# A change to a kernel

A Trainium2 kernel in raw Bass. Each change is traced through the code before it is run; then its result is given, and at the end why.

## The inputs

From the reference program:

~~~python
D_MODEL = 1024
BATCH = 1
SEQ = 1024
DEPTH = 1
DEC_BATCH = 8
DEC_SEQ = 1
PAST_LEN = 1024
PAGE_SIZE = 128
N_META = 16
BLOCK = 128
FOX_HEADS = 8
FOX_DH = 64
FOX_W = FOX_HEADS * FOX_DH
GLA_HEADS = 4
GLA_DK = 64
GLA_DV = 128
GLA_K = GLA_HEADS * GLA_DK
GLA_V = GLA_HEADS * GLA_DV
GLA_RANK = 16
GLA_TAU = 16.0
D_FF = ((-(-8 * D_MODEL // 3) + 255) // 256) * 256
LN_EPS = 1e-5
NORM_EPS = 1e-6
NEG_INF = -1e30
ALPHA = (2.0 * DEPTH) ** 0.25
BETA = (8.0 * DEPTH) ** -0.25
IN_SPLITS = (FOX_W, FOX_W, FOX_W, FOX_HEADS, GLA_K, GLA_K, GLA_V, GLA_V, GLA_RANK, D_MODEL, D_MODEL)
N_IN = sum(IN_SPLITS)
kernel_name = 'fox_gla_hybrid_step'
_drawn_inputs = setup_inputs
def setup_inputs(seed: int = 0) -> dict:
    key = jax.random.key(seed)
    ks = jax.random.split(key, 24)
    n_pages = PAST_LEN // PAGE_SIZE
    n_used = DEC_BATCH * n_pages
    n_pool = n_used + max(1, n_used // 4)
    nrm = lambda k, shape, s: jax.random.normal(k, shape, jnp.float32) * s
    page_table = jax.random.permutation(ks[5], n_pool)[:n_used].reshape(DEC_BATCH, n_pages).astype(jnp.int32)
    return {
        'x_prompt': nrm(ks[0], (BATCH, SEQ, D_MODEL), 1.0),
        'x_sample': nrm(ks[1], (DEC_BATCH, DEC_SEQ, D_MODEL), 1.0),
        'cache_k': nrm(ks[2], (DEPTH, n_pool, PAGE_SIZE, FOX_HEADS, FOX_DH), 1.0),
        'cache_v': nrm(ks[3], (DEPTH, n_pool, PAGE_SIZE, FOX_HEADS, FOX_DH), 1.0),
        'cache_lf': jax.nn.log_sigmoid(nrm(ks[4], (DEPTH, n_pool, PAGE_SIZE, FOX_HEADS), 1.0)),
        'state_gla': nrm(ks[6], (DEPTH, DEC_BATCH, GLA_HEADS, GLA_DK, GLA_DV), 1.0),
        'page_table': page_table,
        'meta': nrm(ks[7], (N_META, D_MODEL), 1.0),
        'w_in': nrm(ks[8], (DEPTH, D_MODEL, N_IN), D_MODEL ** -0.5),
        'b_f': nrm(ks[9], (DEPTH, FOX_HEADS), 0.1),
        'w_a2': nrm(ks[10], (DEPTH, GLA_RANK, GLA_K), GLA_RANK ** -0.5),
        'b_a': nrm(ks[11], (DEPTH, GLA_K), 0.1),
        'gla_norm_g': 1.0 + nrm(ks[12], (DEPTH, GLA_DV), 0.1),
        'w_pa': nrm(ks[13], (DEPTH, FOX_W, D_MODEL), FOX_W ** -0.5),
        'w_pb': nrm(ks[14], (DEPTH, GLA_V, D_MODEL), GLA_V ** -0.5),
        'w_o': nrm(ks[15], (DEPTH, D_MODEL, D_MODEL), D_MODEL ** -0.5 * BETA),
        'ln1_g': 1.0 + nrm(ks[16], (DEPTH, D_MODEL), 0.1),
        'ln1_b': nrm(ks[17], (DEPTH, D_MODEL), 0.05),
        'w_gate': nrm(ks[18], (DEPTH, D_MODEL, D_FF), D_MODEL ** -0.5),
        'w_up': nrm(ks[19], (DEPTH, D_MODEL, D_FF), D_MODEL ** -0.5),
        'w_down': nrm(ks[20], (DEPTH, D_FF, D_MODEL), D_FF ** -0.5 * BETA),
        'ln2_g': 1.0 + nrm(ks[21], (DEPTH, D_MODEL), 0.1),
        'ln2_b': nrm(ks[22], (DEPTH, D_MODEL), 0.05),
    }
def setup_inputs(seed=0):
    import zlib
    import numpy as np
    out = dict(_drawn_inputs(seed))
    spreads = {}
    factors = {'gla_norm_g': 3.72}
    for name, (base, spread) in spreads.items():
        noise = np.random.default_rng([zlib.crc32(name.encode()), seed]).standard_normal(out[name].shape)
        drawn = base * np.exp(spread * noise) if base else spread * noise
        out[name] = jnp.asarray(drawn.astype(out[name].dtype))
    for name, factor in factors.items():
        out[name] = (out[name] * factor).astype(out[name].dtype)
    return out
~~~

## The kernel

This version passes the check below. Parts that the changes do not touch are left out, as marked.

~~~python
from contextlib import ExitStack
import numpy as np
import concourse.bass as bass
from concourse import mybir
F32 = mybir.dt.float32
F32R = mybir.dt.float32r
BF16 = mybir.dt.bfloat16
I32 = mybir.dt.int32
ALU = mybir.AluOpType
ACT = mybir.ActivationFunctionType
AX = mybir.AxisListType.X
P = 128
# ... lines 13 to 15 left out
TP = META + SEQ
# ... lines 17 to 21 left out
FH, DH = 8, 64
FW = FH * DH
# ... lines 24 to 64 left out
SEG = 384
SEGS = -(-TP // SEG)
PER_SEG = SEG // P
def steps_of_a_pair():
    out = []
    for s in range(SEGS):
        q0, q1 = SEG * s, min(SEG * (s + 1), TP)
# ... lines 72 to 76 left out
TILES = steps_of_a_pair()
# ... lines 78 to 88 left out
ST_BANKS, MIX_BANKS, ITEM_BANKS, RING_P = [3, 4], [2, 5], [0, 1], 2
# ... lines 90 to 92 left out
HALF_SLICE = 7
SLICE = 2 * HALF_SLICE
# ... lines 95 to 112 left out
ROUNDS_AT = {14: 0, 15: 1, 16: 2, 17: 3}
# ... lines 114 to 140 left out
OUT_UNITS = [(n, n, c) for n in range(8) for c in range(2)] + [(6, 6, 2), (7, 7, 2)] \
# ... lines 142 to 146 left out
def chunk_of(token):
    return next(c for c, (c0, cw) in enumerate(BODY) if token < c0 + cw)
GLA_COLUMNS = [O_RB + P * m for m in range(GH)] \
    + [c for i in range(2) for c in (O_QB + P * i, O_KB + P * i, O_VB + 2 * P * i, O_VB + 2 * P * i + P)]
SILU = ACT.Silu
KV_STORES = 4
def build(nc, IN, OUT):
    es = ExitStack()
    with es:
        sems = {}
        def sem(name):
            if name not in sems:
                sems[name] = es.enter_context(nc.semaphore(name))
            return sems[name]
        bank_full = [sem(f"bank_full{b}") for b in range(8)]
        bank_free = [sem(f"bank_free{b}") for b in range(8)]
        raw_loaded = [sem(f"raw_loaded{s}") for s in range(RING)]
        psum = es.enter_context(nc.psum_tensor("psum", [P, 8, 512], F32))
        top = [-(-nc.sbuf_base // 32) * 32]
        def size(shape, dt):
            n = int(np.prod(shape[1:])) * (2 if dt == BF16 else 4)
            return -(-n // 32) * 32
        def keep(name, shape, dt=F32):
            t = nc.alloc_sbuf_tensor_at(name, shape, dt, offset=top[0])
            top[0] += size(shape, dt)
            return t
        def region(offset, limit):
            at = [offset]
            def put(name, shape, dt=F32):
                t = nc.alloc_sbuf_tensor_at(name, shape, dt, offset=at[0])
                at[0] += size(shape, dt)
                assert at[0] <= offset + limit, (name, at[0] - offset, limit)
                return t
            return put
        RAW = top[0]
        raw = keep("raw", [P, RING, D])
        WH, WL = top[0], top[0] + size([P, RING, D], F32)
        wh, wl = keep("wh", [P, RING, D], F32R), keep("wl", [P, RING, D], F32R)
        xh = keep("xh", [P, KT, T], F32R)
        XL = top[0]
        xl = keep("xl", [P, KT, T], F32R)
# ... lines 188 to 194 stand in the diff
        bfc = keep("bfc", [FH, 1])
        bac = keep("bac", [P, 2])
        pages = keep("pages", [1, NB * NPAGE], I32)
        eps = keep("eps", [P, 2])
        OHB = top[0]
        oh = keep("oh", [P, 8, T], F32R)
        OLB = top[0]
        ol = keep("ol", [P, 8, T], F32R)
        R1 = top[0]
        R1N = (nc.sbuf_usable_end - R1) // 32 * 32
        HALF = 4 * T * 4
        WA = size([RANK, GK], F32)
        wa2 = nc.alloc_sbuf_tensor_at("wa2", [RANK, GK], F32, offset=R1 + R1N - WA)
        GATED = R1 + R1N - WA - HALF
        at_a = lambda: region(OHB + HALF, HALF)
        at_b = lambda: region(OLB + HALF, HALF)
        xstage = region(R1, R1N - WA)("xstage", [P, 8, D])
        xlast = at_a()("xlast", [TAIL + NB, D])
        a, b = at_a(), at_b()
        fz, fe, lfT = a("fz", [FH, T]), a("fe", [FH, T]), a("lfT", [FH, T])
        negc, lones = b("negc", [FH, TP]), b("lones", [FH, TP])
        alr_early = b("alr_early", [RANK, T])
        c = region(R1, GATED - R1)
        alrT = c("alrT", [RANK, T])
        qb, skv = c("qb", [P, FW]), c("skv", [32 + NB, FW])
        lfp = c("lfp", [P, NB, NPAGE, FH])
        sqT = c("sqT", [P, 4, NB])
# ... lines 222 to 228 stand in the diff
        qk_even, qk_odd = region(GATED, HALF), region(OHB, HALF)
        qk = [[put(f"{x}{e}", [P, T], F32R) for x in ("qh", "ql", "kh", "kl")]
              for e, put in enumerate((qk_even, qk_odd))]
        o32 = nc.alloc_sbuf_tensor_at("o32", [P, 4, T], F32, offset=OLB)
        a, b = at_a(), at_b()
        vx = [a(f"vx{e}", [P, NT, P]) for e in range(2)]
        of, rec = a("of", [P, 2, SEG]), a("rec", [P, SEG])
        low = a("low", [P, P])
        identb = a("identb", [P, P], BF16)
        later = a("later", [P, P], BF16)
        early = a("early", [P, P], BF16)
        cb, k_tok = b("cb", [P, 2, TP]), b("k_tok", [P, NT, P])
        svT, vmask = b("svT", [P, 4, NB]), b("vmask", [P, FH])
        den, spr, po, onum = b("den", [P, NB, FH]), b("spr", [P, NB, FH]), b("po", [P, 4, NB]), b("onum", [P, 4, NB])
        mx, mcol, dmx = b("mx", [P, NB, FH]), b("mcol", [64, 1]), b("dmx", [64, 64])
        dself, dslf, sself = b("dself", [NB, NB, FH]), b("dslf", [NB, NB, FH]), b("sself", [NB, FH])
        sbc, mbc, later_rows = b("sbc", [P, NB, FH]), b("mbc", [P, NB, FH]), b("later_rows", [P, P])
        sqr = nc.alloc_sbuf_tensor_at("sqr", [NB, FW], F32, offset=LFP - size([P, FW], F32) * 2)
        sq_stage = nc.alloc_sbuf_tensor_at("sq_stage", [NB, FW], F32, offset=OLB + 3 * T * 4)
        parts = [nc.alloc_sbuf_tensor_at(f"parts{x}", [P, 2, FW], F32, offset=o)
                 for x, o in enumerate([RAW + 4 * D, RAW + 8 * D, WH + 8 * D])]
        ss = nc.alloc_sbuf_tensor_at("ss", [P, NB, NPAGE, FH], F32, offset=WL + 8 * D)
        lfs = nc.alloc_sbuf_tensor_at("lfs", [P, NB, NPAGE, FH], F32, offset=WL + 8 * D + 2048)
        own_v = [nc.alloc_sbuf_tensor_at(f"own_v{x}", [P, FW], F32,
                                         offset=OLB + HALF + 2 * size([P, T], F32) + 2048 * x) for x in range(2)]
        gated = nc.alloc_sbuf_tensor_at("gated", [P, 4, T], F32, offset=GATED)
        a, b, c = at_a(), at_b(), region(R1 + size([P, T], F32), R1N - WA - HALF - size([P, T], F32))
        qe, ke, go = a("qe", [P, T]), a("ke", [P, T]), a("go", [P, 2, T])
        gx, gy = b("gx", [P, T]), b("gy", [P, T])
        gsq = nc.alloc_sbuf_tensor_at("gsq", [P, 2, T], F32, offset=OLB + HALF)
        sst = b("sst", [P, NB, P])
        gsc = b("gsc", [P, 2, 2, P])
        stt, kvs, stp = b("stt", [P, P]), b("kvs", [P, P]), c("stp", [P, 2, 2, P])
        vb_tok, ke_tok = c("vb_tok", [P, NT, 2 * P]), c("ke_tok", [P, NT, P])
        gvT = nc.alloc_sbuf_tensor_at("gvT", [P, T], F32, offset=OHB + HALF + 2 * size([P, T], F32))
        gl, eg, vs_tok = c("gl", [P, 3, NT]), c("eg", [P, NB]), b("vs_tok", [NB, 2 * P])
        c = region(R1, R1N)
# ... lines 266 to 285 left out
        def f(ap):
            return ap.bitcast(F32)
# ... lines 288 to 295 left out
        def _(sp):
# ... lines 297 to 416 left out
            for g in range(4 * STEPS):
# ... lines 418 to 442 left out
                if j == 3 and x in ROUNDS_AT:
                    for c in range(2 * ROUNDS_AT[x] + 3, 2 * ROUNDS_AT[x] + 5):
# ... lines 445 to 488 left out
                    halves(slot, [(dst[:, k, :], src[:, k, 512 * m:512 * m + 512]) for k in range(2)])
            sp.wait_ge(sem("y_copied"), NT)
            sp.dma_start(gbc[:, 0:1, :], IN["ln2_g"][0:1, :].partition_broadcast(P)).then_inc(sem("gb_loaded"), 16)
            sp.dma_start(gbc[:, 1:2, :], IN["ln2_b"][0:1, :].partition_broadcast(P)).then_inc(sem("gb_loaded"), 16)
            for i, (t0, w) in enumerate(Y_TILES):
                if i < POOL_SHIFTS:
                    sp.wait_ge(sem("y_shifted_pool"), i + 1)
                else:
                    sp.wait_ge(sem("y_shifted"), i + 1 - POOL_SHIFTS)
                dst = OUT["y_prompt"][0, t0 - META:t0 - META + P, :] if w == P else OUT["y_sample"][:, 0, :]
                sp.dma_start(dst, ytok[0:w, i, :]).then_inc(sem("y_stored"), 16)
            sp.wait_ge(sem("y_stored"), 16 * NT)
        @block.gpsimd
        def _(pool):
            pool.memset(raw[:, 0, :], 0.0).then_inc(sem("narrow_zeroed"), 1)
            made = sem("made")
            pool.memset(ident[:, :], 0.0).then_inc(made, 1)
            pool.memset(ones[:, :], 1.0).then_inc(made, 1)
            pool.memset(later[:, :], 0.0).then_inc(made, 1)
            pool.wait_ge(made, 3)
            pool.affine_select(out=ident[:, :], in_=ident[:, :], compare_op=ALU.not_equal, fill=1.0, base=0,
                               pattern=[[-1, P]], channel_multiplier=1).then_inc(sem("ident_ready"), 1)
            pool.wait_ge(sem("ident_ready"), 1)
            pool.affine_select(out=tri[:, :], in_=ones[:, :], compare_op=ALU.is_ge, fill=0.0, base=0,
                               pattern=[[1, P]], channel_multiplier=-1).then_inc(made, 1)
            pool.wait_ge(made, 4)
            pool.affine_select(out=low[:, :], in_=ones[:, :], compare_op=ALU.is_gt, fill=0.0, base=0,
                               pattern=[[-1, P]], channel_multiplier=1).then_inc(made, 1)
            pool.wait_ge(made, 5)
            pool.tensor_copy(identb[:, :], ident[:, :]).then_inc(made, 1)
            pool.wait_ge(made, 6)
            pool.tensor_copy(early[:, :], later[:, :]).then_inc(made, 1)
            pool.wait_ge(made, 7)
            pool.affine_select(out=later[:, :], in_=later[:, :], compare_op=ALU.is_ge, fill=NEG, base=0,
                               pattern=[[-1, P]], channel_multiplier=1).then_inc(made, 1)
            pool.wait_ge(made, 8)
            pool.affine_select(out=early[:, :], in_=early[:, :], compare_op=ALU.is_ge, fill=NEG, base=0,
                               pattern=[[1, P]], channel_multiplier=-1).then_inc(made, 1)
# ... lines 527 to 535 stand in the diff
                pool.wait_ge(raw_loaded[s if p is None or not isinstance(p, int) else raw_of(p)], 32 * use)
                if last is not None:
                    pool.wait_ge(sem("panel_used"), last + 1)
                if isinstance(p, int) and slot_of(p) == 2 and p == 26:
                    pool.wait_ge(sem("round"), ROUNDS)
                apart(pool)
                r = raw_of(p) if isinstance(p, int) else s
                pool.tensor_copy(wh[:, s, :], raw[:, r, :]).then_inc(sem("panel_high"), 1)
                pool.wait_ge(sem("panel_high"), p + 1)
                pool.tensor_tensor(wl[:, s, :], raw[:, r, :], f(wh[:, s, :]), ALU.subtract)\
                    .then_inc(sem("panel_split"), 1)
            for p in range(27):
                split(slot_of(p), raw_use(p), p, last_in(slot_of, p))
            with pool.Fori(27 // RING, PANELS // RING) as i:
                for s in range(RING):
                    split(s, i + raw_use(27 + s) - 27 // RING, RING * i + s, RING * i + s - RING)
            pool.wait_ge(sem("gb_loaded"), 32)
            for i, (t0, w) in enumerate(Y_TILES[:NT - 1]):
                pool.wait_ge(sem("y_centred"), i + 1)
                pool.tensor_tensor(ytok[0:w, i, :], ytok[0:w, i, :], gbc[0:w, 0, :], ALU.mult)\
                    .then_inc(sem("y_gained"), 1)
                if i < POOL_SHIFTS:
                    pool.wait_ge(sem("y_gained"), i + 1)
                    pool.tensor_tensor(ytok[0:w, i, :], ytok[0:w, i, :], gbc[0:w, 1, :], ALU.add)\
                        .then_inc(sem("y_shifted_pool"), 1)
        @block.tensor
        def _(pe):
            B = Banks()
            mm = nc.tensor.matmul
            def take(b):
                if isinstance(B.before(b), int) and B.before(b) == 0:
                    return
                pe.wait_ge(bank_free[b], B.before(b))
            def give(b, ins):
                ins.then_inc(bank_full[b], 1)
                B.use(b)
            def settled(b):
                pe.wait_ge(bank_free[b], B.before(b))
# ... lines 574 to 634 left out
            def turn(parts, banks, extra):
                for g, b in enumerate(banks):
                    take(b)
                    for t in range(4 * g, min(4 * g + 4, NT)):
                        w = width(t)
                        last = turned(psum[0:w, b, (t - 4 * g) * P:(t - 4 * g + 1) * P], parts,
                                      slice(t * P, t * P + w))
                    if g == 2:
                        for m, e in enumerate(extra):
                            last = turned(psum[0:NB, b, (m + 1) * P:(m + 2) * P], e, slice(TP, T))
# ... lines 645 to 679 left out
            def prepare(p):
                qh, ql, kh, kl = qk[p % 2]
                for u, (kind, g) in enumerate(UNITS):
# ... lines 683 to 694 left out
                    parts_ = (kh, kl) if kind == "kt" else (vT,)
                    take(b)
                    for t in range(4 * g, min(4 * g + 4, NT)):
                        w = width(t)
                        last = turned(psum[0:w, b, (t - 4 * g) * P:(t - 4 * g + 1) * P], parts_,
                                      slice(t * P, t * P + w))
# ... lines 701 to 704 left out
                    if g == 2:
                        last = turned(psum[0:NB, b, P:2 * P], parts_, slice(TP, T))
# ... lines 707 to 714 left out
            def scores(p, i, n, rows_before):
                qh, _, kh, _ = qk[p % 2]
# ... lines 717 to 724 left out
                diagonal = d0 < 512
                for h, b in enumerate(ITEM_BANKS):
                    rows = slice(DH * h, DH * h + DH)
                    last = mm(psum[0:nq, b, 0:c1 - c0], qh[rows, i * P:i * P + nq], kh[rows, c0:c1],
                              start=True, stop=not diagonal)
                if diagonal:
                    for b in ITEM_BANKS:
                        last = mm(psum[0:nq, b, d0:d0 + nq], identb[0:nq, 0:nq], later[0:nq, 0:nq],
                                  start=False, stop=True)
                last.then_inc(sem("scores_full"), 1)
            def rows_of(p, s, pieces_before):
                items_free(pieces_before, SEGS * p + s)
                pe.wait_ge(sem("max_split"), SEGS * p + s + 1)
                for h, b in enumerate(ITEM_BANKS):
                    for q in range(PER_SEG):
                        i = PER_SEG * s + q
                        nq = width(i)
                        last = mm(psum[0:2, b, q * P:q * P + nq], nms[0:nq, h, i, :], identr[0:nq, 0:nq],
                                  start=True, stop=True)
                last.then_inc(sem("rows_full"), 1)
            done = {"pieces": 0, "rows": 0}
            def maxima_at(j, x, place):
                for p, (i, n) in events_at(j, x, place):
                    if i == "r":
                        rows_of(p, n, done["pieces"])
                        done["rows"] += 1
                    else:
                        scores(p, i, n, done["rows"])
                        done["pieces"] += 1
            def tile_scores(g):
                j, x = divmod(g, STEPS)
                s, t, c0, n, first, _ = TILES[x]
                qh, ql, kh, kl = qk[j % 2]
                w, off, par = width(t), c0 % SEG, (SEGS * j + s) % 2
                if g > 0:
                    pe.wait_ge(sem("probs_ready"), 2 * g)
                if first:
# ... lines 762 to 780 stand in the diff
                s, t, c0, n, first, end = TILES[x]
                w, off = width(t), c0 % SEG
                if x == 0:
                    n6, n7 = unit_uses(j, len(UNITS))
                    pe.wait_ge(bank_free[6], n6)
                    pe.wait_ge(bank_free[7], n7)
                if first and SEGS * j + s > 0:
                    pe.wait_ge(sem("o_copied"), 2 * (SEGS * j + s))
                pe.wait_ge(sem("probs_ready"), 2 * (g + 1))
                for part, b in enumerate(MIX_BANKS):
                    for h in range(2):
                        cols = slice(DH * h, DH * h + DH)
                        left = vx[j % 2][0:w, t, cols] if part == 0 else ones[0:w, cols]
                        last = mm(psum[cols, b, off:off + n], left, pt[0:w, g % RING_P, h, 0:n], start=first,
                                  stop=end)
                last.then_inc(sem("mixed_in"), 1)
            for b in range(6):
                settled(b)
            filler = prepare(0)
            flat = lambda t: t[:, :, :, :].rearrange("q b p h -> q (b p h)")
            def sample_sums(u):
                b = (u + 1) % 2
                items_free(len(PIECES) * 4, SEGS * 4)
                if u > 2:
                    pe.wait_ge(sem("sums_read"), u - 2)
                if u == 1:
                    pe.wait_ge(sem("dself_ready"), 2)
                    last = mm(psum[:, b, 0:64], ones[0:NB, :], dself[:, :, :].rearrange("a b h -> a (b h)"),
                              start=True, stop=True)
                elif u == 2:
                    pe.wait_ge(sem("lfs_ready"), 1)
                    pe.wait_ge(sem("lf_loaded"), 16 * NB * NPAGE)
                    mm(bank(b), ones[:, :], flat(lfs), start=True, stop=False)
                    mm(bank(b), later_rows[:, :], flat(lfp), start=False, stop=False)
                    last = mm(psum[:, b, :].rearrange("q (b p h) -> q b p h", b=NB, p=NPAGE), ones[0:NB, :],
                              dslf[:, :, :].unsqueeze(2).to_broadcast([NB, NB, NPAGE, FH]), start=False, stop=True)
                elif u == 3:
                    pe.wait_ge(sem("mx_ready"), 1)
                    last = nc.tensor.transpose(psum[0:64, b, 0:P], mx[:, :, :].rearrange("q b h -> q (b h)"),
                                               ident[:, :])
                elif u == 4:
                    pe.wait_ge(sem("dmx_ready"), 1)
                    last = mm(psum[:, b, 0:64], ones[0:64, :], dmx[:, :], start=True, stop=True)
                else:
                    pe.wait_ge(sem("sprobs_ready"), 2)
                    last = mm(bank(b), ones[:, :], flat(ss), start=True, stop=True)
                last.then_inc(sem("sums_full"), 1)
            def value_round(r):
                n, half = divmod(r, 2)
                b = value_bank(n)
                for c in (2 * r, 2 * r + 1):
                    pe.wait_ge(sem(f"values_loaded{c % 3}"), 32 * (c // 3 + 1))
                if half == 0:
                    if n < 2:
                        pe.wait_ge(sem("sums_read"), 4 + n)
                    else:
                        pe.wait_ge(sem("po_ready"), n - 1)
                for q in range(4):
                    last = mm(psum[32 * q:32 * q + FH, b, :], ss[:, n, 4 * half + q, :],
                              parts[(2 * r + q // 2) % 3][:, q % 2, :], start=(half == 0), stop=(half == 1))
                last.then_inc(sem("round"), 1)
            def sample_outputs(n):
                b = value_bank(n)
                pe.wait_ge(sem("own_ready"), n + 1)
                for m in range(4):
# ... lines 846 to 851 stand in the diff
                    filler = prepare(j + 1) if j < 3 else gate_chunks()
                if g == -3:
                    turn_sample_queries()
                if g == 0:
                    pe.wait_ge(sem("sq_staged"), 1)
# ... lines 857 to 874 stand in the diff
            def gate_logits(i, banks):
                pe.wait_ge(sem("params_loaded"), 16 * 7)
                pe.wait_ge(sem("alr_loaded"), 16)
                for c, (c0, cw) in enumerate(CHUNKS):
                    take(banks[c])
                    last = mm(psum[:, banks[c], 0:cw], wa2[:, i * P:(i + 1) * P], alrT[:, c0:c0 + cw], start=True,
                              stop=True)
                    give(banks[c], last)
            def whole(panel, c, name):
                for _ in chunk(panel, slot_of(panel), c, FRONT[name][c]):
                    pass
            G0 = PAN_GLA + GH
            whole(G0 - 1, 0, "gate")
            gate_logits(0, FRONT["logits"])
            whole(G0 - 1, 1, "gate")
            value_round(4)
            sample_outputs(1)
            whole(G0 - 1, 2, "gate")
            value_round(5)
            whole(G0, 0, "q")
            value_round(6)
            sample_outputs(2)
            whole(G0, 1, "q")
            value_round(7)
            whole(G0, 2, "q")
            value_round(8)
            sample_outputs(3)
            whole(G0 + 1, 0, "k")
            value_round(9)
            whole(G0 + 1, 1, "k")
            value_round(10)
            sample_outputs(4)
            whole(G0 + 1, 2, "k")
            value_round(11)
            whole(G0 + 2, 0, "v0")
            value_round(12)
            sample_outputs(5)
            whole(G0 + 2, 1, "v0")
            value_round(13)
            whole(G0 + 2, 2, "v0")
            value_round(14)
# ... lines 916 to 919 left out
            value_round(15)
# ... lines 921 to 931 left out
            for i in range(2):
# ... lines 933 to 958 left out
                def within(c):
                    n, b = width(c), 2 * (c % 2)
                    cols = slice(c * P, c * P + n)
# ... lines 962 to 964 left out
                    for h in range(2):
                        rows = slice(64 * h, 64 * h + 64)
# ... lines 967 to 994 left out
                for h in range(2):
                    rows = slice(64 * h, 64 * h + 64)
# ... lines 997 to 1018 left out
            def unit(slot, b, c, x, begins=False, half=None):
# ... lines 1020 to 1022 left out
                for k in range(8):
                    first = mm(out, wt(wh, slot, k), x[0][:, k, c0:c0 + cw], start=(k == 0), stop=False)
                    if begins and k == 0:
# ... lines 1026 to 1044 left out
            for x, (n, m, c) in enumerate(OUT_UNITS):
# ... lines 1046 to 1050 left out
                unit((PAN_O + n) % RING, x % 6, c, (oh, ol), begins=(c == 0 and n < 7) or (c == 2 and n >= 7),
# ... lines 1052 to 1074 left out
            for q in range(3):
                pe.wait_ge(sem("panel_split"), p + q + 1)
                for c in range(2):
                    if q == 0:
                        pe.wait_ge(sem("x1_split"), 2 * c + 1)
                    unit(q, (A3, B3)[q % 2][c], c, (xh, xl), begins=(q == 0 and c == 0),
# ... lines 1081 to 1084 left out
            for q in range(3):
                unit(q, (A3, B3)[q % 2][2], 2, (xh, xl), begins=(q > 0),
# ... lines 1087 to 1120 left out
            for i, (t0, w) in enumerate(Y_TILES):
# ... lines 1122 to 1124 left out
                for m in range(2):
                    slot, out = (4 + m) % RING, psum[0:w, 2 * (i % 4) + m, :]
                    for k in range(2):
                        high, low_ = hh[:, k, t0:t0 + w], hl[:, k, t0:t0 + w]
                        part = slice(k * 512, (k + 1) * 512)
# ... lines 1130 to 1134 left out
        def _(act):
# ... lines 1136 to 1180 left out
            def unit(p, u):
# ... lines 1182 to 1184 left out
                qh, ql, kh, kl = qk[p % 2]
                if kind in "qk":
                    filled(b)
                    if p == 0 and (kind, g) == ("q", 2):
                        do(sqT[:, 0, :], psum[:, b, TP - c0:T - c0], ACT.Copy, scale=DH ** -0.5)\
                            .then_inc(sem("sq_copied"), 1)
                    do((qh if kind == "q" else kh)[:, c0:c0 + cw], psum[:, b, 0:cw], ACT.Copy,
                       scale=DH ** -0.5 if kind == "q" else 1.0).then_inc(sem("qk_high"), 1)
                    B.use(b)
                    if p == 0 and g == 2:
                        for m in (() if kind == "q" else (1, 2, 3)):
                            act.wait_ge(sem("sq_full"), 3)
                            do(sqT[:, m, :], psum[:, 5, NB * m:NB * m + NB], ACT.Copy, scale=DH ** -0.5)\
# ... lines 1198 to 1224 left out
            def row_copy(p, s):
                act.wait_ge(sem("rows_full"), SEGS * p + s + 1)
                n, par = min(SEG, TP - SEG * s), (SEGS * p + s) % 2
                for h, b in enumerate(ITEM_BANKS):
                    do(nmT[DH * h:DH * h + 2, par, 0:n], psum[0:2, b, 0:n], ACT.Copy)\
# ... lines 1230 to 1234 left out
            def probabilities(g):
                j, x = divmod(g, STEPS)
                s, t, c0, n, _, _ = TILES[x]
# ... lines 1238 to 1241 left out
                for h, b in enumerate(ST_BANKS):
                    do(pt[0:w, g % RING_P, h, 0:n], psum[0:w, b, 0:n], ACT.Exp,
                       bias=negc_tok[0:w, t, 2 * j + h:2 * j + h + 1]).then_inc(sem("probs_ready"), 1)
            def mix_copy(j, s):
                n = min(SEG, TP - SEG * s)
# ... lines 1247 to 1319 left out
            def values_turned(v, banks):
                for g, b in enumerate(banks):
                    filled(b)
                    cols = slice(v * P, (v + 1) * P)
# ... lines 1324 to 1358 left out
            for i in range(2):
# ... lines 1360 to 1386 left out
                for hh_ in range(2):
                    rows = slice(64 * hh_, 64 * hh_ + 64)
# ... lines 1389 to 1391 left out
                for hh_ in range(2):
                    rows = slice(64 * hh_, 64 * hh_ + 64)
# ... lines 1394 to 1442 left out
            def root(c):
                c0, cw = BODY[c]
                b = next(b for kind, d, b in NORM_SUMS if (kind, d) == ("square", c))
# ... lines 1446 to 1528 left out
                if i > 0:
                    w = Y_TILES[i - 1][1]
                    act.wait_ge(sem("y_scales"), i)
                    do(ytok[0:w, i - 1, :], ytok[0:w, i - 1, :], ACT.Identity, scale=ysd[0:w, i - 1:i],
                       bias=yms[0:w, i - 1:i]).then_inc(sem("y_centred"), 1)
            act.wait_ge(sem("lf_stored"), 48)
            act.wait_ge(sem("skv_stored"), 32)
        @block.vector
        def _(dve):
            B = Banks()
            ve = nc.vector
            def filled(b):
                dve.wait_ge(bank_full[b], B.after(b))
            def read(b, ins):
                ins.then_inc(bank_free[b], 1)
                B.use(b)
            def settled(b):
                dve.wait_ge(bank_free[b], B.before(b))
            def skip(banks):
                for b in banks:
                    B.use(b)
            chain = [0]
            def link(ins):
                chain[0] += 1
                ins.then_inc(sem("dve_steps"), 1)
                dve.wait_ge(sem("dve_steps"), chain[0])
            for n in range(2 * NT):
                t, g, b = n // 2, n % 2, XT_BANKS[n]
                rows = P if t < 8 else TAIL + NB
                dve.wait_ge(sem("xh_ready"), n + 1)
                src = bank(b).rearrange("p (k c) -> p k c", k=4)[:, :, 0:rows]
                cols = slice(t * P, t * P + rows)
                read(b, ve.tensor_tensor(xl[:, 4 * g:4 * g + 4, cols], src, f(xh[:, 4 * g:4 * g + 4, cols]),
                                         ALU.subtract))
            skip(A3)
            link(ve.memset(lones[:, :], 1.0))
            for b in range(8):
# ... lines 1566 to 1571 stand in the diff
            ve.tensor_tensor(lfT[:, :], lfT[:, :], fe[:, :], ALU.subtract).then_inc(sem("lf_ready"), 1)
            dve.wait_ge(sem("lf_ready"), 1)
            ve.tensor_tensor_scan(negc[:, :], lones[:, :], lfT[:, 0:TP], 0.0, ALU.mult, ALU.subtract)\
                .then_inc(sem("negc_ready"), 1)
            filled(3)
            ve.tensor_copy(slf[:, :], psum[0:NB, 3, NT * FH:(NT + 1) * FH]).then_inc(sem("slf_ready"), 1)
            link(ve.tensor_copy(lf_tok[0:TAIL, 8, :], psum[0:TAIL, 3, 8 * FH:9 * FH]))
            read(3, ve.tensor_copy(lf_tok[:, 0:8, :], psum[:, 3, 0:8 * FH].rearrange("p (t h) -> p t h", h=FH)))
            filled(4)
            link(ve.memset(negc_tok[:, 8, :], 0.0))
            link(ve.tensor_copy(negc_tok[0:TAIL, 8, :], psum[0:TAIL, 4, 8 * FH:9 * FH]))
            read(4, ve.tensor_copy(negc_tok[:, 0:8, :], psum[:, 4, 0:8 * FH].rearrange("p (t h) -> p t h", h=FH)))
            settled(4)
            dve.sem_inc(sem("negc_turned"), 1)
            def unit(p, u):
                kind, g = UNITS[u]
                b = unit_bank(len(UNITS) * p + u)
                c0, cw = CHUNKS[g]
                qh, ql, kh, kl = qk[p % 2]
                if kind in "qk":
                    high, lower = (qh, ql) if kind == "q" else (kh, kl)
                    filled(b)
                    dve.wait_ge(sem("qk_high"), 6 * p + u + 1)
                    read(b, ve.scalar_tensor_tensor(
                        out=lower[:, c0:c0 + cw], in0=psum[:, b, 0:cw], scalar=DH ** -0.5 if kind == "q" else 1.0,
                        in1=f(high[:, c0:c0 + cw]), op0=ALU.mult, op1=ALU.subtract))
                elif kind == "kt":
                    if g == 0:
                        if p > 0:
                            dve.wait_ge(sem("kv_stored"), KV_STORES * 16 * p)
                        else:
                            dve.wait_ge(sem("alr_stored"), 16)
                    filled(b)
                    if g < 2:
                        ins = ve.tensor_copy(k_tok[:, 4 * g:4 * g + 4, :],
                                             bank(b).rearrange("p (t c) -> p t c", t=4))
                    else:
# ... lines 1609 to 1626 left out
            def max_split(p, s):
                i0 = PER_SEG * s
                blocks = slice(i0, i0 + PER_SEG)
# ... lines 1630 to 1632 left out
                for n in range(1, s + 1):
                    link(ve.tensor_tensor(whole, whole, nmax[:, :, n, blocks], ALU.min))
                if p > 0:
                    dve.wait_ge(sem("rows_full"), SEGS * (p - 1) + s + 1)
                link(ve.tensor_copy(nms[:, :, blocks, 0], whole))
# ... lines 1638 to 1645 left out
            def outputs(j, s):
                n = min(SEG, TP - SEG * s)
                dve.wait_ge(sem("o_copied"), 2 * (SEGS * j + s + 1))
                link(ve.reciprocal(rec[:, 0:n], of[:, 1, 0:n]))
                ve.tensor_tensor(o32[:, j, SEG * s:SEG * s + n], of[:, 0, 0:n], rec[:, 0:n], ALU.mult)\
                    .then_inc(sem("o_read"), 1)
            def keys_part(c):
# ... lines 1653 to 1656 left out
                link(ve.tensor_tensor(k, k, qb[:, :].unsqueeze(1).to_broadcast([P, 2, FW]), ALU.mult))
                ve.tensor_reduce(ss[:, n, 2 * q:2 * q + 2, :], k.rearrange("q p (h d) -> q p h d", d=DH), AX, ALU.add)\
                    .then_inc(sem("keys_used"), 1)
            def diagonal(out, src):
                return ve.tensor_tensor(out[:, :, :], src[:, :].unsqueeze(1).to_broadcast([NB, NB, FH]),
                                        ident[0:NB, 0:NB].unsqueeze(2).to_broadcast([NB, NB, FH]), ALU.mult)
            def forget_sums():
                dve.wait_ge(sem("lf_loaded"), 16 * NB * NPAGE)
                link(ve.tensor_copy(later_rows[:, :], low[:, :]))
                link(ve.memset(vmask[:, :], 0.0))
                for q in range(4):
                    link(ve.tensor_copy(vmask[32 * q:32 * q + FH, :], ident[0:FH, 0:FH]))
                link(ve.memset(lfs[:, :, :, :], 0.0))
                for p in reversed(range(NPAGE - 1)):
                    link(ve.tensor_tensor(lfs[:, :, p, :], lfs[:, :, p + 1, :], lfp[:, :, p + 1, :], ALU.add))
                ve.sem_inc(sem("lfs_ready"), 1)
            def own_scores():
                dve.wait_ge(sem("stok"), 4)
                dve.wait_ge(sem("sqr_loaded"), 16)
                link(ve.tensor_tensor(sqr[:, :], sqr[:, :], skv[0:NB, :], ALU.mult))
                link(ve.tensor_reduce(sself[:, :], sqr[:, :].rearrange("b (h d) -> b h d", d=DH), AX, ALU.add))
                diagonal(dself, sself).then_inc(sem("dself_ready"), 1)
                diagonal(dslf, slf).then_inc(sem("dself_ready"), 1)
            def sums(u):
# ... lines 1681 to 1685 left out
                elif u == 2:
# ... lines 1687 to 1689 left out
                    link(ve.tensor_reduce(mx[:, :, :], ss[:, :, :, :].rearrange("q b p h -> q b h p"), AX, ALU.max))
# ... lines 1691 to 1705 left out
                else:
# ... lines 1707 to 1709 left out
                    link(ve.tensor_tensor(den[:, :, :], den[:, :, :], spr[:, :, :], ALU.add))
                    link(ve.reciprocal(den[:, :, :], den[:, :, :]))
            def own(n):
# ... lines 1713 to 1718 left out
                ve.tensor_tensor(own_v[n % 2][:, :].rearrange("q (g d) -> q g d", d=DH),
                                 bank(b).rearrange("q (g d) -> q g d", d=DH),
                                 vmask[:, :].unsqueeze(2).to_broadcast([P, FH, DH]), ALU.mult)\
# ... lines 1722 to 1754 left out
            def logits(i, banks):
# ... lines 1756 to 1766 left out
                for c in range(NT):
                    cols = slice(c * P, c * P + width(c))
                    link(ve.tensor_tensor_scan(gy[:, cols], ones[:, 0:width(c)], gx[:, cols], 0.0,
                                               ALU.mult, ALU.add))
            def decay_rows(i):
                full = gy[:, 0:8 * P].rearrange("p (c t) -> p c t", t=P)
                link(ve.tensor_copy(gl[:, 0, 0:8], full[:, :, P - 1]))
                link(ve.tensor_copy(gl[:, 0, 8:9], gy[:, TP - 1:TP]))
                link(ve.tensor_copy(gl[:, 2, 0:8], full[:, :, P // 2 - 1]))
                link(ve.tensor_copy(gl[:, 2, 8:9], gy[:, 8 * P + TAIL // 2 - 1:8 * P + TAIL // 2]))
# ... lines 1777 to 1783 left out
                link(ve.memset(gx[:, TP:T], 1.0))
                link(ve.memset(gy[:, TP:T], 1.0))
# ... lines 1786 to 1797 left out
            link(ve.memset(stp[:, :, :, :], 0.0))
# ... lines 1799 to 1825 left out
            for hh_ in range(2):
                rows = slice(64 * hh_, 64 * hh_ + 64)
# ... lines 1828 to 1830 left out
                link(ve.tensor_tensor(o, mine, svT[rows, :, :], ALU.mult))
                link(ve.tensor_tensor(o, po[rows, :, :], o, ALU.add))
                link(ve.tensor_tensor(o, o, dd, ALU.mult))
            link(ve.tensor_copy(oh[:, 0:4, TP:T], onum[:, :, :]))
            ve.tensor_tensor(ol[:, 0:4, TP:T], onum[:, :, :], f(oh[:, 0:4, TP:T]), ALU.subtract)\
                .then_inc(sem("samples_done"), 1)
            for i in range(2):
# ... lines 1838 to 1846 left out
                link(ve.tensor_tensor(sst[:, :, :], sst[:, :, :],
                                      eg[:, :].unsqueeze(2).to_broadcast([P, NB, P]), ALU.mult))
                for m in range(4):
                    b = G_VB[m]
                    filled(b)
                    for q in range(2):
                        n = 2 * m + q
                        for h in range(2):
                            rows = slice(64 * h, 64 * h + 64)
                            ins = ve.scalar_tensor_tensor(
# ... lines 1857 to 1867 left out
                for c in range(NT):
                    n, par, b = width(c), c % 2, 2 * (c % 2)
                    filled(b)
                    if c >= 2:
                        dve.wait_ge(bank_full[4 + par], B.before(4 + par))
                    read(b, ve.tensor_tensor(gsc[0:n, par, :, 0:n],
                                             psum[0:n, b:b + 2, 0:n],
                                             tri[0:n, 0:n].unsqueeze(1).to_broadcast([n, 2, n]), ALU.mult))
                    filled(6 + par)
                    for h in range(2):
                        rows = slice(64 * h, 64 * h + 64)
                        ins = ve.tensor_scalar(kvs[rows, :], psum[rows, 6 + par, h * P:(h + 1) * P],
                                               gl[rows, 1, c:c + 1], None, ALU.mult)
                        if h == 1:
                            read(6 + par, ins)
                        else:
                            ins.then_inc(sem("kvs_half"), 1)
                    settled(6 + par)
# ... lines 1886 to 1888 left out
                    else:
                        ins = ve.scalar_tensor_tensor(out=stt[:, :], in0=stt[:, :], scalar=gl[:, 0, c:c + 1],
# ... lines 1891 to 1895 left out
                    if c < NT - 1:
                        if c > 0:
                            dve.wait_ge(bank_full[4 + (c - 1) % 2], B.before(4 + (c - 1) % 2))
                        for h in range(2):
                            rows = slice(64 * h, 64 * h + 64)
# ... lines 1901 to 1907 left out
                for h in range(2):
                    dve.wait_ge(sem("root_ready"), 2 * i + h + 1)
                    link(ve.tensor_tensor(go[:, h, :], go[:, h, :], gsq[:, h, :], ALU.mult))
# ... lines 1911 to 1939 left out
            for c, (c0, cw) in enumerate(BODY):
                for q in range(2):
                    dve.wait_ge(sem("mixed_high"), 2 * c + q + 1)
                    four = slice(4 * q, 4 * q + 4)
# ... lines 1944 to 1947 left out
            def residual(x):
                _, m, c = OUT_UNITS[x]
                c0, cw = BODY[c]
                b, cols = x % 6, slice(c0, c0 + cw)
# ... lines 1952 to 1961 left out
                else:
                    dve.wait_ge(sem("ysum_part"), added[c])
                    ins = ve.tensor_tensor(ysum[:, cols], ysum[:, cols], y, ALU.add)
                if all(d != c for _, _, d in OUT_UNITS[x + 1:]):
# ... lines 1966 to 1986 left out
            def normalise(c):
# ... lines 1988 to 1990 left out
                link(ve.reciprocal(r, r))
# ... lines 1992 to 1995 left out
            def lows(c, q):
                c0, cw = BODY[c]
                four = slice(4 * q, 4 * q + 4)
# ... lines 1999 to 2068 left out
            def moments(i):
# ... lines 2070 to 2079 left out
                link(ins)
                ve.bn_aggr(out=ymv[0:w, i, :], in_=ystat[0:w, i, :]).then_inc(sem("y_moments"), 1)
            def scales(i):
                w = Y_TILES[i][1]
                dve.wait_ge(sem("y_deviation"), i + 1)
                link(ve.reciprocal(ysd[0:w, i:i + 1], ysd[0:w, i:i + 1]))
# ... lines 2086 to 2088 left out
            def shift(i):
                w = Y_TILES[i][1]
                y = ytok[0:w, i, :]
                if i == NT - 1:
                    dve.wait_ge(sem("y_centred"), NT)
                    link(ve.tensor_tensor(y, y, gbc[0:w, 0, :], ALU.mult))
# ... lines 2095 to 2105 left out
_OUTS = [("y_prompt", (1, SEQ, D)), ("y_sample", (NB, 1, D)),
         ("k_prompt", (1, 1, TP, FH, DH)), ("v_prompt", (1, 1, TP, FH, DH)), ("lf_prompt", (1, 1, TP, FH)),
         ("gla_prompt", (1, 1, GH, GDK, GDV)),
         ("k_sample", (1, NB, 1, FH, DH)), ("v_sample", (1, NB, 1, FH, DH)), ("lf_sample", (1, NB, 1, FH)),
         ("gla_sample", (1, NB, GH, GDK, GDV))]
def kernel(**inputs):
# ... lines 2112 to 2116 left out
    for name in inputs:
        a = _np.ascontiguousarray(inputs[name])
        arrays[f"in_{name}"] = a
        ins[name] = nc.dram_tensor(f"in_{name}", a.shape, mybir.dt.from_np(a.dtype), kind="ExternalInput").ap()
# ... lines 2121 to 2124 left out
    return tuple(r.results[0][f"out_{name}"] for name, _ in _OUTS)
~~~

## The check

Each version is built for the chip and then run in the instruction-level simulator with its race detector on. The run must end, and the outputs must be finite and agree with the reference within bounds. A version can fail by a data race, a semaphore race, a deadlock, NaN or inf, wrong values, a read of memory that it has not written, or a refusal by the build. The simulator fills memory that was never written with NaN and refuses most reads of bytes that still belong to an earlier tile. The race detector takes semaphore waits and drains, with what follows from them, as order. Queue order serves between TensorE's matmuls and transposes, except in the row-tile case below; on another engine it does not order a compute instruction's write after an earlier compute instruction's read, whatever the distance. It also counts as data races, when nothing orders them, two engines on one PSUM bank and 32-partition quadrant, reads included; two matmuls from different row tiles of one tiling mode into one bank and quadrant; and two Pool instructions in which different Q7 cores both read or both write the same 16 partitions, the cores being counted from each operand's start partition. A wait on an engine's compute instruction covers its earlier compute instructions. Most reads of SBUF or PSUM bytes last written under another tensor's name are refused, padding included.

## Change 1, to the kernel above

~~~diff
--- before.py
+++ after.py
@@ -188,7 +188,7 @@
         ident = keep("ident", [P, P])
         identr = keep("identr", [P, P], F32R)
         ones = keep("ones", [P, P])
-        onesr = keep("onesr", [DH + 2, P], F32R)
+        onesr = keep("onesr", [P, P], F32R)
         tri = keep("tri", [P, P])
         lnp = keep("lnp", [P, 4, KT])
         gng = keep("gng", [P, 1])
@@ -222,7 +222,7 @@
         slf = c("slf", [NB, FH])
         LFP = R1 + size([P, T], F32) + 2 * size([P, FW], F32)
         pt = c("pt", [P, RING_P, 2, SEG])
-        nmT = c("nmT", [DH + 2, 2, SEG], F32R)
+        nmT = c("nmT", [P, 2, SEG], F32R)
         nmax, nms = c("nmax", [P, 2, 3, NT]), c("nms", [P, 2, NT, 2], F32R)
         negc_tok, lf_tok = c("negc_tok", [P, NT, FH]), c("lf_tok", [P, NT, FH])
         vT = nc.alloc_sbuf_tensor_at("vT", [P, T], F32, offset=R1)
@@ -527,9 +527,11 @@
             pool.wait_ge(made, 9)
             pool.tensor_copy(identr[:, :], ident[:, :]).then_inc(made, 1)
             pool.wait_ge(made, 10)
+            pool.memset(onesr[:, :], 0.0).then_inc(made, 1)
+            pool.wait_ge(made, 11)
             pool.tensor_copy(onesr[0:2, :], ones[0:2, :]).then_inc(made, 1)
             pool.tensor_copy(onesr[DH:DH + 2, :], ones[DH:DH + 2, :]).then_inc(made, 1)
-            pool.wait_ge(made, 12)
+            pool.wait_ge(made, 13)
             pool.memset(eps[:, 0:1], 1e-6).then_inc(made, 1)
             pool.memset(eps[:, 1:2], 1e-5).then_inc(sem("consts_ready"), 1)
             def split(s, use, p, last):
@@ -762,19 +764,18 @@
                     pe.wait_ge(sem("rows_ready"), 2 * (SEGS * j + s + 1))
                 keys, queries = slice(P * t, P * t + w), slice(c0, c0 + n)
                 diagonal = c0 == P * t
-                for a, b_, start in ((kh, qh, True), (kh, ql, False), (kl, qh, False)):
-                    for h, b in enumerate(ST_BANKS):
-                        rows = slice(DH * h, DH * h + DH)
-                        mm(psum[0:w, b, 0:n], a[rows, keys], b_[rows, queries], start=start, stop=False)
-                for h, b in enumerate(ST_BANKS):
-                    rows = slice(DH * h, DH * h + 2)
-                    last = mm(psum[0:w, b, 0:n], onesr[rows, 0:w], nmT[rows, par, off:off + n], start=False,
-                              stop=not diagonal)
                 if diagonal:
                     m = min(P, n)
                     for b in ST_BANKS:
-                        last = mm(psum[0:w, b, 0:m], identb[0:w, 0:w], early[0:w, 0:m], start=False,
-                                  stop=True)
+                        mm(psum[0:w, b, 0:m], identb[0:w, 0:w], early[0:w, 0:m], start=True, stop=False)
+                for a, b_, begins in ((kh, qh, not diagonal), (kh, ql, False), (kl, qh, False)):
+                    for h, b in enumerate(ST_BANKS):
+                        rows = slice(DH * h, DH * h + DH)
+                        mm(psum[0:w, b, 0:n], a[rows, keys], b_[rows, queries], start=begins, stop=False)
+                for h, b in enumerate(ST_BANKS):
+                    rows = slice(DH * h, DH * h + DH)
+                    last = mm(psum[0:w, b, 0:n], onesr[rows, 0:w], nmT[rows, par, off:off + n], start=False,
+                              stop=True)
                 last.then_inc(sem("tile_full"), 1)
             def mix(g):
                 j, x = divmod(g, STEPS)
@@ -846,6 +847,9 @@
                     last = mm(psum[:, b, m:m + 1], own_v[n % 2][:, m * P:(m + 1) * P], ones[:, 0:1], start=True,
                               stop=True)
                 last.then_inc(sem("own_summed"), 1)
+            def fill():
+                for _ in range(HALF_SLICE):
+                    next(filler, None)
             for g in range(-STEPS, 4 * STEPS + 1):
                 j, x = divmod(g, STEPS)
                 if x == 0 and 0 <= j < 4:
@@ -857,18 +861,16 @@
                 if 0 <= g < 4 * STEPS:
                     tile_scores(g)
                 maxima_at(j, x, 0)
-                for _ in range(HALF_SLICE):
-                    next(filler, None)
                 if g >= 1:
                     mix(g - 1)
+                if j == 3 and x in ROUNDS_AT:
+                    value_round(ROUNDS_AT[x])
+                fill()
                 maxima_at(j, x, 1)
                 if j == 3:
                     for u in SUMS_AT.get(x, ()):
                         sample_sums(u)
-                    if x in ROUNDS_AT:
-                        value_round(ROUNDS_AT[x])
-                for _ in range(HALF_SLICE):
-                    next(filler, None)
+                fill()
             sample_outputs(0)
             pe.wait_ge(sem("probs_ready"), 2 * STEPS * 4)
             pe.wait_ge(sem("o_copied"), 2 * SEGS * 4)
@@ -1566,6 +1568,7 @@
                 settled(b)
             link(ve.memset(nmax[:, :, 1:3, :], 3e38))
             link(ve.memset(nmax[:, :, 0, :], 0.0))
+            link(ve.memset(nmT[:, :, :], 0.0))
             dve.wait_ge(sem("fz_ready"), 3)
             link(ve.tensor_scalar(lfT[:, :], fz[:, :], 0.0, None, ALU.min))
             dve.wait_ge(sem("fe"), 3)
~~~

### Trace

1. The diff in order:
 - `onesr` goes from `[DH + 2, P]` to `[P, P]`, F32R.
 - `nmT` goes from `[DH + 2, 2, SEG]` to `[P, 2, SEG]`, F32R.
 - Pool gets `memset(onesr)`, a wait for `made` 11, and 12 becomes 13.
 - `tile_scores` (banks 3 and 4): the mask matmul moves to the front with `start=True`. The `onesr`/`nmT` matmul uses 64 rows instead of 2 and always stops.
 - `fill()` is a new helper of `HALF_SLICE` steps.
 - PE loop: `mix(g - 1)` and `value_round` move ahead of the first fill, and the round also moves ahead of `maxima_at(j, x, 1)` and `sample_sums`.
 - DVE gets `link(ve.memset(nmT[:, :, :], 0.0))`.

2. Space. `size` multiplies `shape[1:]` only. `onesr` stays 128*4 = 512 bytes and `nmT` stays 2*384*4 = 3072 bytes per partition. No later offset moves.

3. Pool counts. `made` reaches 10 with the `identr` copy. The memset makes 11 and is waited for, the two copies make 12 and 13, and `wait_ge(made, 13)` follows. The eps memset makes 14, unwaited here as before. Does a copy race with the memset on rows 0:2 or 64:66? `pool.wait_ge(made, 11)` closes it. The extra wait also respects the Trainium skill's GPSIMD page, which says consecutive Pool instructions do not order the Q7 cores. The first ten values keep their meaning. Any wait on `made` from another engine would be in omitted lines.

4. Is a memset to F32R legal? Both new memsets write SBUF, on engines that memset elsewhere. The printed passing lines produce F32R by copies and arithmetic only, so the dtype has no printed precedent in a memset. The Trainium skill does not say that memset excludes it. Zero has the same value in any rounding. This remains an unproven builder point, not a fault found.

5. Where does `nmT` lie, and who owns those bytes before? T = 1048. From R1: `alrT` 4192, `qb` and `skv` to 8288, `lfp` to 10336, `sqT` to 10464, `slf` to 10496, `pt` 6144 bytes to 16640, `nmT` 16640 to 19712, then `nmax` 224 bytes. `xstage` covers R1 to 32768, so `nmT` and `nmax` both lie in its slice 4 (16384 to 20480). Can the memset hit staged x still being transposed? It stands after `for b in range(8)` with `settled(b)` and directly after the `nmax` memsets, which overwrite the same slice. The waits that release `nmax` release `nmT`.

6. Is the DVE memset ordered with ACT's row copies and PE's reads? `row_copy` waits for `rows_full`. PE raises that after `pe.wait_ge(sem("max_split"), ...)`, and DVE raises `max_split` later in its program than the linked memset. So memset, max_split, rows_full, row_copy is a chain, and PE waits for `rows_ready` before the read. Rows 2..63 and 66..127 of both parities hold zero from the memset under the name `nmT`. Row copies write only `DH * h:DH * h + 2`. The columns `off:off + n` stay inside 384.

7. Value of the widened matmul. For h=0 the rows are 0:64: `onesr` is one in rows 0 and 1 and zero in 2..63, and `nmT` is zero there. For h=1 the rows are 64:128, with ones in 64 and 65. The sum is the old two-row sum plus 62 products of 0*0. No NaN enters, because both zero areas were written.

8. Written bits for a diagonal tile, say t=0, c0=0, n=384, m=128. `identb` with `start=True` clears the whole bank's bits over four quadrants, writes columns 0:128 and sets them. The `kh`/`qh` matmul with `start=False` adds on 0:128 and overwrites 128:384, where the bits are clear. The next ones add everywhere, and the last has `stop=True`. The Trainium skill's PSUM page gives exactly this rule. A tile with `diagonal` false has `begins` true for the first pair, as before. For t=8, w=16 and n=16: quadrant 0 alone is cleared, and every following matmul has the same 16 output partitions. Both heads use separate banks, so one `start` does not clear the other's.

9. Does putting the mask first alter the values? Unmasked entries start from 0. Masked entries start from NEG and remain hugely negative, so the exponential yields zero either way. Finite operands give no inf.

10. Row tiles. In bank 3 the 64-row matmuls all use rows 0:64, and in bank 4 rows 64:128. The mask uses K=128, a different tiling mode; at t=8 it uses K=16, a 32-row mode against 64-row mode. The changed sequence therefore puts no two different row tiles of one mode in one bank within a tile. The previous tile was drained through `probs_ready` at `pe.wait_ge(sem("probs_ready"), 2 * g)`.

11. `fill` closes over `filler`, which the loop reassigns in the same enclosing function, so it draws from the current generator. Fourteen steps per g remain. Pair j's preparation is still fully consumed at g = 18j - 1, before `mix` waits for banks 6 and 7 at x=0 of j.

12. Can `mix(g - 1)` before the fill deadlock? It waits for `probs_ready` 2g, which `tile_scores(g)` already awaited, so that adds nothing. For the first tile of a segment it also waits for `o_copied`. Segments hold 3, 6 and 9 tiles, so x=3's mix is issued at x=4 and needs segment 0's copy, whose input was finished by the mix issued at x=3. ACT would block only if its order put a unit copy fed by step 4's first fill ahead of `mix_copy`. ACT's loop is in omitted lines, so this is open. The printed lines show a full step of slack.

13. Does the earlier `value_round` lose an ordering? Round 0 at x=14 waits for `sums_read` 4, round 2 at x=16 for 5. The probabilities in `ss` are certified by `pe.wait_ge(sem("sprobs_ready"), 2)` in `sample_sums(5)`, which must precede round 0. Within one x the sums now follow the round, so sum 5 at x=14 would leave a race, and sum 4 at x=14 would deadlock. `SUMS_AT` is in omitted lines. The step layout has room for five sums in x=9..13, after the last segment begins at x=9, but that placement is not printed. Nothing printed puts a sum at x>=14.

14. Value loads: round 1 at x=15 needs chunk 3, which SP issues in its x=14 step. The round now comes seven filler steps earlier. SP's other waits in that step are omitted. Chunks 0 to 2 are outside that loop, and chunk 3 needs only round 0, at x=14.

15. Weighing. The data changes close: zeroed rows, bit semantics, bank and tile use, and counts. What stays open is the F32R memset, ACT's order around `mix_copy`, and `SUMS_AT`, none with a printed contradiction. The riskiest new access is PE's read of `nmT` rows 2..63, closed by the linked DVE memset ahead of `max_split`. The forecast is a pass, with a residual chance of refusal, race or deadlock.

Verdict before the run: it passes the check (chance of passing: 72 in 100).

### Result

The version was refused by the build.

~~~text
AssertionError: memset: ap has dtype dt.float32r, which MEMSET cannot write (the compiler back end fails NEFF generation with NCC_IXCG864, an ISA check); memset a float32 bitcast of the access pattern instead, ap.bitcast(dt.float32), which fills it with the constant's float32 bits (a float32r matmul truncates the low 12 mantissa bits of whatever the tile holds)
  line 2126, in kernel: build(nc, ins, outs)
  line 501, in build: @block.gpsimd
  line 530, in _: pool.memset(onesr[:, :], 0.0).then_inc(made, 1)
~~~

## Trying a fix

Step 4 found the place but called it unproven: the message settles that MEMSET cannot write float32r. Line 530 is Pool's `onesr` memset; DVE's `link(ve.memset(nmT[:, :, :], 0.0))` has the same slip, so both need the float32 view, `f(...)`, whose zero bits stay zero when truncated.

~~~diff
--- before.py
+++ after.py
@@ -528,5 +528,5 @@
             pool.tensor_copy(identr[:, :], ident[:, :]).then_inc(made, 1)
             pool.wait_ge(made, 10)
-            pool.memset(onesr[:, :], 0.0).then_inc(made, 1)
+            pool.memset(f(onesr[:, :]), 0.0).then_inc(made, 1)
             pool.wait_ge(made, 11)
             pool.tensor_copy(onesr[0:2, :], ones[0:2, :]).then_inc(made, 1)
@@ -1569,5 +1569,5 @@
             link(ve.memset(nmax[:, :, 1:3, :], 3e38))
             link(ve.memset(nmax[:, :, 0, :], 0.0))
-            link(ve.memset(nmT[:, :, :], 0.0))
+            link(ve.memset(f(nmT[:, :, :]), 0.0))
             dve.wait_ge(sem("fz_ready"), 3)
             link(ve.tensor_scalar(lfT[:, :], fz[:, :], 0.0, None, ALU.min))
~~~

Both memsets now write float32 through `f`, which `build` defines ahead of the engine blocks and the kernel already uses on F32R tiles. Bytes, tensor names and counts stay the same, and zero has the same bits in both types. What the refusal may have hidden remains: the placement of `SUMS_AT` against the earlier round, the order of ACT around `mix_copy`, and a possible rule that a float32r matmul's operands be written as float32r. A pass is likelier than not. Chance of passing: 76 in 100.

The patched version stopped with an error in the simulator.

~~~text
RuntimeError: I-4151: start=False matmul into psum accumulates into some of its elements and overwrites others (their has_written bits differ): an earlier matmul of the group wrote a different footprint
~~~

### A second try, on top of the first

The first fault is gone: the build now passes and the simulator stops on one that it hid. The message prints no line, so the place is inferred from code. In `tile_scores` a diagonal tile such as t=0 has n=384 and m=128. The change's `identb` matmul, with `start=True`, clears the bank's bits and sets columns 0:128 only. The `kh`/`qh` matmul, with `begins` False, then accumulates on 0:128 and overwrites 128:384, as step 8 described and accepted; the check refuses that mix. The group's first matmul has to write all n columns. `early` has only 128 columns, so the mask cannot; `kh`/`qh` can. The mask therefore goes after those pairs, before `onesr`/`nmT`, which still stops. The printed `scores` already starts with the whole footprint.

~~~diff
--- before.py
+++ after.py
@@ -765,12 +765,12 @@
                 keys, queries = slice(P * t, P * t + w), slice(c0, c0 + n)
                 diagonal = c0 == P * t
+                for a, b_, begins in ((kh, qh, True), (kh, ql, False), (kl, qh, False)):
+                    for h, b in enumerate(ST_BANKS):
+                        rows = slice(DH * h, DH * h + DH)
+                        mm(psum[0:w, b, 0:n], a[rows, keys], b_[rows, queries], start=begins, stop=False)
                 if diagonal:
                     m = min(P, n)
                     for b in ST_BANKS:
-                        mm(psum[0:w, b, 0:m], identb[0:w, 0:w], early[0:w, 0:m], start=True, stop=False)
-                for a, b_, begins in ((kh, qh, not diagonal), (kh, ql, False), (kl, qh, False)):
-                    for h, b in enumerate(ST_BANKS):
-                        rows = slice(DH * h, DH * h + DH)
-                        mm(psum[0:w, b, 0:n], a[rows, keys], b_[rows, queries], start=begins, stop=False)
+                        mm(psum[0:w, b, 0:m], identb[0:w, 0:w], early[0:w, 0:m], start=False, stop=False)
                 for h, b in enumerate(ST_BANKS):
                     rows = slice(DH * h, DH * h + DH)
~~~

The first pair now sets the bits of all n columns in each bank, so the mask and every later matmul only accumulate. Row tiles stay clean: each bank has one 64-row tile, and the mask runs with K=128 or, at t=8, K=16, another mode. No count moves. Left open are `SUMS_AT` against the earlier rounds and the order of ACT, which the early stop may have hidden; a pass remains likelier. Chance of passing: 80 in 100.

The patched version passed the check.

The passing run confirms both memset views and the patched sequence together; the mask's move was not tested without the views, and the patched version was not run on a chip. The patch cures the fault for the check and gives up one part of the change, the mask ahead of the `kh`/`qh` pairs. The 64-row `onesr`/`nmT` matmul and its stop stay. The second cause's n=384 rests on the left-out body of `steps_of_a_pair`. The second try's "has to write all n columns" is stricter than the rule: a narrower first matmul also keeps it when the later ones are split so that none meets both set and clear bits.

## Why change 1 failed

The deciding rule is the builder's: MEMSET takes no float32r output, because the compiler back end's ISA check fails on it. Before the change every printed memset wrote a tensor declared without `F32R`, and the `F32R` constants were filled by `tensor_copy`.

The second fault is a rule of the simulator. In this kernel a matmul with `start=False` has to find the written bits of its whole output alike, all set or all clear. Before the change the `kh`/`qh` matmul opened every group over all n columns, so the narrower mask found only set bits.

On the chip, by the Trainium skill's PSUM page, each element adds where its bit is set and overwrites where it is clear, so the mixed output of the version with only the memset views would have been well defined there. For that second fault the check alone objects.

On a chip. The build refuses this version, so no program exists and nothing reaches a chip.

On a chip. The build refuses this version, so no program exists and nothing reaches a chip.

The trace in hindsight. Step 4 went wrong in its conclusion. It asked "Is a memset to F32R legal?", noted correctly that the printed lines give no precedent, and still called it "not a fault found". Step 15 then counted it as a residual risk.

The printed code gave a hint, though not the rule. The printed memsets go to tensors such as `ident`, `ones`, `later`, `lones` and `vmask`, while `identr` and the two row pairs of `onesr` are filled by `tensor_copy`, and `def f(ap)` stood ready. These show a habit, not a prohibition, so only knowledge of the builder's rule decides it.

Step 8 described the mixed bits exactly and has the chip's rule right, but it took that rule for the check's. Step 15's "bit semantics" therefore did not close. The printed group of `scores`, whole footprint first and mask after, was the safe pattern to compare with.

Step 12's "already awaited" does not hold at the last iteration, g = `4 * STEPS`, where `tile_scores` is not called and `mix(g - 1)` makes the wait itself; this did not decide the result. The points that steps 12 and 13 left open, the order of ACT around `mix_copy` and `SUMS_AT`, did not stop the patched version.

To carry over. When a change adds a memset, check the declared dtype of its target: MEMSET refuses a float32r access pattern, while a float32 bitcast of it is accepted, and `tensor_copy` can also fill such a tile, as it does for `identr`. When a change reorders an accumulation group, check that each `start=False` matmul finds the written bits of its output all set or all clear: here the simulator refused a matmul that accumulated into part of its output and overwrote the rest. A first matmul over the whole footprint is one way to ensure it.
